# A change to a kernel

A Trainium2 kernel in raw Bass. Each change is traced through the code before it is run; then its result is given, and at the end why.

## The inputs

From the reference program:

~~~python
D_MODEL = 1024
BATCH = 1
SEQ = 128
DEPTH = 2
DEC_BATCH = 1
DEC_SEQ = 256
PAST_LEN = 128
GRID_W = 64
FN_WIDTH = D_MODEL // 4
FN_GROUPS = 4
FN_GROUP_DIM = FN_WIDTH // FN_GROUPS
DA_WIDTH = D_MODEL // 2
DA_HEADS = 4
DA_VDIM = DA_WIDTH // DA_HEADS
DA_HALF = DA_VDIM // 2
HG_WIDTH = D_MODEL // 4
HG_HEADS = 4
HG_DK = HG_WIDTH // HG_HEADS
HG_DV = HG_WIDTH // HG_HEADS
MIX_WIDTH = FN_WIDTH + DA_WIDTH + HG_WIDTH
PROJ_WIDTH = FN_WIDTH + 3 * DA_WIDTH + 5 * HG_WIDTH
CHUNK = 64
Q_BLOCK = 128
ROPE_THETA = 10000.0
N_EXPERTS = 64
TOP_K = 8
N_GROUPS = 8
TOPK_GROUPS = 4
D_EXPERT = 128
D_SHARED = 128
ROUTED_SCALE = 2.5
EPS = 1e-6
kernel_name = "hybrid_fnet_diffattn_hgrn2_moe_dit_step"
_drawn_inputs = setup_inputs
def setup_inputs(seed: int = 0) -> dict:
    key = jax.random.key(seed)
    ks = jax.random.split(key, 26)
    def nrm(k, shape, s):
        return jax.random.normal(k, shape, jnp.float32) * s
    return {
        'x_prompt': nrm(ks[0], (BATCH, SEQ, D_MODEL), 1.0),
        'x_sample': nrm(ks[1], (DEC_BATCH, DEC_SEQ, D_MODEL), 1.0),
        'cache_k': nrm(ks[2], (DEC_BATCH, DEPTH, PAST_LEN, DA_HEADS, 2 * DA_HALF), 1.0),
        'cache_v': nrm(ks[3], (DEC_BATCH, DEPTH, PAST_LEN, DA_HEADS, DA_VDIM), 1.0),
        'state_hgrn': nrm(ks[4], (DEC_BATCH, DEPTH, 2, HG_HEADS, HG_DK, HG_DV), 0.5),
        'c': nrm(ks[5], (DEC_BATCH, D_MODEL), 1.0),
        'c_ctx': nrm(ks[6], (D_MODEL,), 1.0),
        'w_ada': nrm(ks[7], (DEPTH, D_MODEL, 6 * D_MODEL), 0.5 * D_MODEL ** -0.5),
        'b_ada': nrm(ks[8], (DEPTH, 6 * D_MODEL), 0.02),
        'norm_g': 1.0 + nrm(ks[9], (DEPTH, 2, D_MODEL), 0.02),
        'w_in': nrm(ks[10], (DEPTH, D_MODEL, PROJ_WIDTH), D_MODEL ** -0.5),
        'w_fourier': nrm(ks[11], (DEPTH, FN_WIDTH, FN_WIDTH), FN_WIDTH ** -0.5),
        'lambdas': nrm(ks[12], (DEPTH, 4, DA_HALF), 0.1),
        'attn_norm_g': 1.0 + nrm(ks[13], (DEPTH, DA_VDIM), 0.02),
        'lower_bounds': nrm(ks[14], (DEPTH, 2, HG_WIDTH), 1.0),
        'hg_norm_g': 1.0 + nrm(ks[15], (DEPTH, HG_DV), 0.02),
        'w_out': nrm(ks[16], (DEPTH, MIX_WIDTH, D_MODEL), MIX_WIDTH ** -0.5),
        'w_router': nrm(ks[17], (DEPTH, D_MODEL, N_EXPERTS), D_MODEL ** -0.5),
        'router_bias': nrm(ks[18], (DEPTH, N_EXPERTS), 0.01),
        'w_gate': nrm(ks[19], (DEPTH, N_EXPERTS, D_MODEL, D_EXPERT), D_MODEL ** -0.5),
        'w_up': nrm(ks[20], (DEPTH, N_EXPERTS, D_MODEL, D_EXPERT), D_MODEL ** -0.5),
        'w_down': nrm(ks[21], (DEPTH, N_EXPERTS, D_EXPERT, D_MODEL), D_EXPERT ** -0.5),
        'ws_gate': nrm(ks[22], (DEPTH, D_MODEL, D_SHARED), D_MODEL ** -0.5),
        'ws_up': nrm(ks[23], (DEPTH, D_MODEL, D_SHARED), D_MODEL ** -0.5),
        'ws_down': nrm(ks[24], (DEPTH, D_SHARED, D_MODEL), D_SHARED ** -0.5),
        'final_g': 1.0 + nrm(ks[25], (D_MODEL,), 0.02),
    }
def setup_inputs(seed=0):
    import zlib
    import numpy as np
    out = dict(_drawn_inputs(seed))
    spreads = {}
    factors = {'state_hgrn': 5.483, 'hg_norm_g': 2.892, 'final_g': 2.779}
    for name, (base, spread) in spreads.items():
        noise = np.random.default_rng([zlib.crc32(name.encode()), seed]).standard_normal(out[name].shape)
        drawn = base * np.exp(spread * noise) if base else spread * noise
        out[name] = jnp.asarray(drawn.astype(out[name].dtype))
    for name, factor in factors.items():
        out[name] = (out[name] * factor).astype(out[name].dtype)
    return out
~~~

## The kernel

This version passes the check below. Parts that the changes do not touch are left out, as marked.

~~~python
from contextlib import ExitStack
import concourse.bass as bass
from concourse import mybir
F32 = mybir.dt.float32
F32R = mybir.dt.float32r
U8 = mybir.dt.uint8
I32 = mybir.dt.int32
U32 = mybir.dt.uint32
ALU = mybir.AluOpType
ACT = mybir.ActivationFunctionType
AX = mybir.AxisListType
P = 128
EPS = 1e-6
ROUTED_SCALE = 2.5
TOPK_GROUPS = 4
LOG_DECAY_FLOOR = 2.0611536e-09
NEVER = 3.0e38
# ... lines 18 to 38 stand in the diff
        out[name] = (at, at + width)
        at += width
    return out, at
class Signal:
    def __init__(self, sem, start=0, layer=1):
        self.sem, self.start, self.layer = sem, start, layer
    def at(self, l, n):
        return self.start + l * self.layer + n
class InOrder:
    def __init__(self, eng, sem, start, layer, depth):
        self.eng, self.sem, self.start, self.layer, self.depth = eng, sem, start, layer, depth
# ... lines 50 to 55 left out
    def leave(self):
        want = {"start": self.start, "layer": self.layer}.get(self.phase, self.n)
        assert self.n == want, (self.phase, self.n, want)
    def after(self, ins):
        self.n += 1
        ins.then_inc(self.sem, 1)
        self.eng.wait_ge(self.sem, self.base + self.n)
class Banks:
    def __init__(self, banks, full, empty, depth):
        self.banks, self.full_sem, self.empty_sem, self.depth = banks, full, empty, depth
        self.count = {"start": [0] * 8, "layer": [0] * 8, "final": [0] * 8}
        self.uses = {"start": {}, "layer": {}, "final": {}}
        self.turn = 0
    def plan(self, phase, stage, n, bank=None, each=1):
        for i in range(n):
            b = bank[i] if bank is not None else self.turn % 8
            if bank is None:
                self.turn += 1
            self.uses[phase][stage, i] = (b, self.count[phase][b])
            self.count[phase][b] += each
    def plan_one(self, phase, stage, i, bank):
        self.uses[phase][stage, i] = (bank, self.count[phase][bank])
        self.count[phase][bank] += 1
    def enter(self, phase, l=0):
        self.phase, self.l = phase, l
    def _at(self, stage, i, more):
        b, nth = self.uses[self.phase][stage, i]
        if self.phase != "start":
            nth = nth + self.count["start"][b]
        if self.phase == "layer":
            nth = self.l * self.count["layer"][b] + nth
        if self.phase == "final":
            nth = nth + self.depth * self.count["layer"][b]
        return b, nth + more
    def claim(self, pe, stage, i=0, more=0):
        b, v = self._at(stage, i, more)
        pe.wait_ge(self.empty_sem[b], v + 1)
        return self.banks[b]
    def filled(self, ins, stage, i=0):
        ins.then_inc(self.full_sem[self.uses[self.phase][stage, i][0]], 1)
    def read(self, eng, stage, i=0, more=0):
        b, v = self._at(stage, i, more + 1)
        eng.wait_ge(self.full_sem[b], v)
        return self.banks[b]
    def emptied(self, ins, stage, i=0):
        ins.then_inc(self.empty_sem[self.uses[self.phase][stage, i][0]], 1)
    def wait_emptied(self, eng, stage, i=0, more=0):
        b, v = self._at(stage, i, more + 1)
        eng.wait_ge(self.empty_sem[b], v + 1)
def trunk_program(nc, T, CF, CM, y_prompt, y_sample, new_k, new_v, new_state):
    DEPTH, _, _, DH, VD = T["cache_k"].shape[1], 0, 0, T["cache_k"].shape[3], T["cache_k"].shape[4]
    D = T["x_prompt"].shape[2]
    NJ = D // P
    NTILE = (T["x_prompt"].shape[1] + T["x_sample"].shape[1]) // P
    TOK = NTILE * P
    SPAN = (slice(0, P), slice(P, TOK))
# ... lines 112 to 116 left out
    E = T["w_router"].shape[2]
# ... lines 118 to 124 left out
    assert PROJ == HB0 + 2 * HW and NTILE == 3 and D == 1024 and E % NSLOT == 0
    ctx = ExitStack()
    with ctx:
# ... lines 128 to 137 left out
        slab = sb("slab", [P, 12 * D])
        slab_used = [0]
        def mixer(*shape):
# ... lines 141 to 145 left out
            assert slab_used[0] <= 12 * D
# ... lines 147 to 150 left out
        slab_slots = [slab[:, i * 3 * D:(i + 1) * 3 * D] for i in range(4)]
# ... lines 152 to 154 left out
        h_hi_slot = nc.alloc_sbuf_tensor_at("h_hi_slot", [P, 3 * D], F32, offset=h_hi_at)
# ... lines 156 to 172 left out
        assert UNIT <= 6 * TOK
# ... lines 174 to 178 left out
        rstd, rms = norm_t[:, 0:TOK], norm_t[:, TOK:2 * TOK]
# ... lines 180 to 188 left out
        mod_rows = sb("mod_rows", [P, 2, D])
        scond_wide = sb("scond_wide", [P, NJ, GROUP])
# ... lines 191 to 202 left out
        final_g = hflat[:, 0:D]
# ... lines 204 to 250 left out
        def scratch(*shape):
            n = 1
            for k in shape:
                n *= k
            v = work[:, at[0]:at[0] + n]
            at[0] += n
            assert at[0] <= 8 * TOK
            return v.rearrange("p (a b) -> p a b", a=shape[0]) if len(shape) == 2 else v
        score, biased, gsel = scratch(NTILE, E), scratch(NTILE, E), scratch(NTILE, E)
        tops, gsum = scratch(NTILE * NG, 8), scratch(NTILE, NG)
        cmp_a, cmp_b = scratch(NTILE, NG * NG), scratch(NTILE, NG * NG)
# ... lines 262 to 271 stand in the diff
        slot_f = sb("slot_f", [P, 2, NTILE * TOP_K])
        row_less_empty = sb("row_less_empty", [P, NTILE * TOP_K])
        row_table = sb("row_table", [P, NUNITS], U32)
        token_table = sb("token_table", [P, NUNITS], U32)
        of_slot = hflat[:, 0:NTILE * TOP_K * P].rearrange("p (k s) -> p k s", k=NTILE * TOP_K)
        of_unit = xT[:, :, :, :].rearrange("p a j s -> p (a j s)")[:, 0:NTILE * TOP_K * NUNITS].rearrange("p (k u) -> p k u", u=NUNITS)
        tie_row = sb("tie_row", [P, E])
        tie_col = sb("tie_col", [E, 1])
        window_ids = sb("window_ids", [P, P])
        expert_col = sb("expert_col", [E, 1])
        owner_i = sb("owner_i", [1, E + NXW], I32)
# ... lines 283 to 285 left out
        sil, act, actT = tail[:, 0, :, :], tail[:, 1, :, :], tail[:, 2, :, :]
        matched = norm_t[:, 4 * E:4 * E + TOP_K * E].rearrange("p (k e) -> p k e", k=TOP_K)
        x_slots = [x_rows[:, i, :] for i in range(NTILE)] + [ring[:, i, 3 * D:4 * D] for i in range(NSLOT)]
        def flat(ap):
            return ap.rearrange("p c t -> p (c t)")
        coff, _ = const_offsets()
        def const(name):
            a, b = coff[name]
            return consts[:, a:b]
        ident = const("ident")
        rows_dram = nc.dram_tensor("rows_scratch", (TOK, D), F32, kind="Internal").ap()
        sums_dram = nc.dram_tensor("sums_scratch", (TOK * TOP_K, D), F32, kind="Internal").ap()
        banks = Banks([ctx.enter_context(nc.psum_tensor(f"bank{b}", [P, 512], F32)) for b in range(8)],
                      [sem(f"bank{b}_full") for b in range(8)], [sem(f"bank{b}_empty") for b in range(8)], DEPTH)
        CUTS = len(HALVES)
        NLEV = CUTS + 2
        banks.plan("start", "xT", 2 * NTILE)
        banks.turn = 0
        for stage, n in (("ada0", 2), ("ms1", 1), ("modT0", 2), ("ada1", 2), ("modT1", 2),
# ... lines 305 to 307 left out
            banks.plan("layer", stage, n)
        for use in range(2 * NTILE * NLEV):
            if use == 2 * NTILE:
                banks.plan("layer", "modT3", 2)
            banks.plan_one("layer", "lev", use, banks.turn % 8)
            banks.turn += 1
        for stage, n in (("st", 2), ("ho", 2)):
            banks.plan("layer", stage, n)
# ... lines 316 to 326 left out
            if u >= 3 and UNITS[u - 3][1] == 0:
                banks.plan_one("layer", "o", UNITS[u - 3][0], 6 + UNITS[u - 3][0] % 2)
        banks.turn = 0
        for stage, n in (("ada4", 2), ("oT", NTILE), ("hgT", 2), ("modT4", 2)):
            banks.plan("layer", stage, n)
        for stage, n in (("out", NJ), ("ms2", 1), ("ada5", 2), ("router", 1),
                         ("hr", 2 * NTILE), ("modT5", 2)):
            banks.plan("layer", stage, n)
# ... lines 335 to 340 stand in the diff
        for stage, b in (("XTa", 0), ("XTb", 1), ("GU", 2), ("AT", 3), ("Ya", 4), ("Yb", 5)):
            banks.plan("layer", stage, 1, [b], each=NUNITS)
        banks.plan("layer", "yT", 2 * NTILE, [6, 7, 0, 1, 2, 3])
        banks.plan("final", "rows", 2 * NTILE)
        consts_in = sem("consts_in")
        mod_params_in = sem("mod_params_in")
        params_in = sem("params_in")
        slot_full = [sem(f"slot{s}_full") for s in range(NSLOT)]
# ... lines 349 to 352 left out
        xslot_full = [sem(f"xslot{s}_full") for s in range(XSLOT - NSLOT)]
# ... lines 354 to 364 left out
        sil_ready = Signal(sem("sil_ready"), 0, NUNITS)
# ... lines 366 to 413 left out
        def modulation_blocks(m, halves=(0, 1)):
            for half in halves:
                fixed.append((f"ada{m}", [(4, 1024, 0, lambda l, m=m, half=half:
                                           w_ada_v[l][:, 4 * half:4 * half + 4, m * D:(m + 1) * D])]))
# ... lines 418 to 420 left out
        for name, c0 in (("q", Q0), ("k", K0), ("v", V0)):
            fixed.append((name, [(NJ, 512, 0, lambda l, c0=c0: in_cols(l, c0, 512))]))
            if name == "q":
                modulation_blocks(2, (1,))
        fixed.append(("fn+hq", [(NJ, 256, 0, lambda l: in_cols(l, 0, 256)), (NJ, 256, 2048, lambda l: in_cols(l, HQ0, 256))]))
        fixed.append(("hif", [(NJ, 512, 0, lambda l: in_cols(l, HI0, 512))]))
        fixed.append(("hbg", [(NJ, 512, 0, lambda l: in_cols(l, HB0, 512))]))
        for m in (3, 4):
            modulation_blocks(m)
        for half in range(2):
            fixed.append(("out", [(4, 1024, 0, lambda l, half=half: w_out_v[l][:, 4 * half:4 * half + 4, :])]))
        modulation_blocks(5)
        NFIX = len(fixed)
        assert NFIX % NSLOT == 0
        landed, fix_sum = [], [0] * NSLOT
# ... lines 436 to 453 stand in the diff
        def load_slot(i):
            s, turn = i % XSLOT, i // XSLOT
            if s < XSLOT - NSLOT:
                where = slab_slots[s] if s < 4 else h_hi_slot[:, :]
# ... lines 458 to 465 stand in the diff
        def block_of(name, nth=0):
            return [b for b, (n, _) in enumerate(fixed) if n == name][nth]
        last_fill = {block_of("q"): ("q", DH - 1), block_of("k"): ("k", DH - 1), block_of("v"): ("v", NTILE - 1),
                     block_of("fn+hq"): ("hq", 1), block_of("hif"): ("hif", NTILE - 1), block_of("hbg"): ("hbg", NTILE - 1),
                     block_of("out", 1): ("out", NJ - 1)}
        for m in range(6):
            last_fill[block_of(f"ada{m}", 1)] = (f"ada{m}", 1)
        split_blocks = [b for b, (n, _) in enumerate(fixed) if n in ("q", "k", "v", "fn+hq", "hif", "hbg")]
# ... lines 474 to 502 left out
        def uses_of(i, bufs=3):
            return sum(1 for n in range(NUNITS) if n % bufs == i)
        block = ctx.enter_context(nc.Block())
        @block.sync
        def _(sp):
# ... lines 508 to 515 left out
            for l in range(DEPTH):
                banks.enter("layer", l)
                for b, (_, parts) in enumerate(fixed):
# ... lines 519 to 522 left out
                def load_owner(i, w):
                    dst, full, _ = load_slot(i)
                    sources = (w_gate_all, w_up_all, w_down_all)
                    if w < E:
                        e = sp.value_load(owner_i[0:1, w:w + 1], min_val=0, max_val=E - 1)
                        for k, src in enumerate(sources):
                            sp.dma_start(dst[:, k * D:(k + 1) * D], src[bass.ds(e + l * E, 1)].rearrange("o p n -> (o p) n")).then_inc(full, 16)
                    else:
                        e = sp.value_load(owner_i[0:1, w:w + 1], min_val=0, max_val=NOBODY)
                        for k, src in enumerate(sources):
                            sp.dma_start(dst[:, k * D:(k + 1) * D], src[bass.ds((e & (E - 1)) + l * E, 1)].rearrange("o p n -> (o p) n"),
                                         cond=e < E).then_inc(full, 16)
# ... lines 535 to 537 left out
                for i, (n, w) in enumerate(loads):
                    if i >= XSLOT:
                        banks.read(sp, "Yb", 0, loads[i - XSLOT][0])
                    elif i >= XSLOT - NSLOT:
                        slot_released(sp, l, NFIX + i - (XSLOT - NSLOT))
# ... lines 543 to 555 left out
        def _(pool):
# ... lines 557 to 565 left out
            for l in range(DEPTH):
# ... lines 567 to 593 left out
                for i, src in enumerate((T["ws_gate"][l].rearrange("(p j) f -> p (j f)", j=NJ),
                                         T["ws_up"][l].rearrange("(p j) f -> p (j f)", j=NJ), T["ws_down"][l])):
                    pool.dma_start(w_shared[:, i * D:(i + 1) * D], src).then_inc(shared_in, 16)
# ... lines 597 to 602 left out
                def gather(n):
                    if n >= XBUF:
                        banks.read(pool, "XTb", 0, n - XBUF)
                    u = order_of_units[n]
                    pool.indirect_dma_start(x_slots[n % XBUF], None, rows_dram, bass.IndirectOffsetOnAxis(ap=token_table[:, u:u + 1], axis=0),
                                            bounds_check=TOK - 1, oob_is_err=False).then_inc(x_in[n % XBUF], 16)
                def keep(n):
                    banks.wait_emptied(pool, "Ya", 0, n)
                    banks.wait_emptied(pool, "Yb", 0, n)
                    u = order_of_units[n]
# ... lines 613 to 621 left out
        def _(pe):
            mm = nc.tensor.matmul
# ... lines 624 to 641 left out
            for l in range(DEPTH):
# ... lines 643 to 787 left out
                for n in range(NLEV):
# ... lines 789 to 792 left out
                    for t in range(NTILE):
                        for odd in range(2):
                            use = (n * NTILE + t) * 2 + odd
                            bk = banks.claim(pe, "lev", use)
                            r = slice(HK * odd, HK * (odd + 1))
                            for c in range(2):
                                last = mm(bk[:, c * P:(c + 1) * P], ka[r, c, t * P:(t + 1) * P],
                                          qa[r, c, t * P:(t + 1) * P], start=True, stop=True)
                            banks.filled(last, "lev", use)
                pe.wait_ge(kdec_ready.sem, kdec_ready.at(l, 1))
                for i, tiles in enumerate(((0, 0), (1, 2))):
                    bk = banks.claim(pe, "st", i)
                    for d, t in enumerate(tiles):
                        for a in range(2):
                            last = mm(bk[:, (2 * d + a) * P:(2 * d + a + 1) * P], kdec[:, 2 * i + d, a * P:(a + 1) * P],
                                      hv[:, t, a * P:(a + 1) * P], start=True, stop=True)
                    banks.filled(last, "st", i)
# ... lines 810 to 812 left out
                for odd in range(2):
                    bk = banks.claim(pe, "ho", odd)
                    r = slice(HK * odd, HK * (odd + 1))
                    for t in range(NTILE):
                        for c in range(2):
# ... lines 818 to 820 left out
                            last = mm(out, aT[:, 0, t, hd * P:(hd + 1) * P], v, start=True, stop=(t == 0))
                            if t > 0:
                                for d in range(2):
                                    src = state0 if (t == 1) == (d == 0) else st_mid
                                    last = mm(out, qdec[r, 2 * d + c, t * P:(t + 1) * P], src[r, 2 * d + c, :],
                                              start=False, stop=(d == 1))
                    banks.filled(last, "ho", odd)
                pe.wait_ge(rope_done.sem, rope_done.at(l, 1))
                banks.wait_emptied(pe, "ckT")
                for u in range(NU + 3):
                    if u < NU:
                        t, hd = UNITS[u]
                        keys = slice(0, P) if t == 0 else slice(P, KEYS)
                        for m in range(2):
                            bk = banks.claim(pe, "sc", 2 * u + m)
                            r = slice(m * DK, (m + 1) * DK)
                            last = mm(bk[:, 0:keys.stop - keys.start], qT[r, hd, t * P:(t + 1) * P], kT[r, hd, keys],
                                      start=True, stop=True)
                            banks.filled(last, "sc", 2 * u + m)
                    if 2 <= u < NU + 2:
                        v = u - 2
                        bk = banks.claim(pe, "wT", v)
# ... lines 843 to 845 left out
                        banks.filled(last, "wT", v)
                    if u >= 3:
                        v = u - 3
                        t, hd = UNITS[v]
                        if hd == 0:
                            obk = banks.claim(pe, "o", t)
                        banks.wait_emptied(pe, "wT", v)
                        srcs = [val[:, 0, :]] if t == 0 else [val[:, 1, :], val[:, 2, :], cache_v[:, :]]
                        for i, src in enumerate(srcs):
                            last = mm(obk[:, hd * P:(hd + 1) * P], wT[:, v % 2, i * P:(i + 1) * P], src[:, hd * VD:(hd + 1) * VD],
                                      start=(i == 0), stop=(i == len(srcs) - 1))
                        if hd == DH - 1:
                            banks.filled(last, "o", t)
                modulation_product(4)
                for t in range(NTILE):
                    bk = banks.claim(pe, "oT", t)
# ... lines 862 to 864 left out
                    banks.filled(last, "oT", t)
                pe.wait_ge(hnorm_ready.sem, hnorm_ready.at(l, 1))
                for c in range(2):
                    bk = banks.claim(pe, "hgT", c)
                    for t in range(NTILE):
                        last = tr(bk[:, t * P:(t + 1) * P], gate_o[:, t, c * P:(c + 1) * P], ident)
                    banks.filled(last, "hgT", c)
# ... lines 872 to 877 left out
                def square_summed(j):
                    if j == 0:
                        banks.claim(pe, "ms2")
                    pe.wait_ge(squared.sem, squared.at(l, 2 + j))
                    bk = banks.banks[banks.uses["layer"]["ms2", 0][0]]
                    ins = mm(bk[:, 0:TOK], ones[:, :], squares[:, j, :], start=(j == 0), stop=(j == NJ - 1))
                    if j == NJ - 1:
                        banks.filled(ins, "ms2")
                for half in range(2):
                    w = block_in(pe, l, block_of("out", half)).rearrange("p (c n) -> p c n", c=4)
                    for j in range(NJ):
                        if half == 0:
                            banks.claim(pe, "out", j)
                        bk = banks.banks[banks.uses["layer"]["out", j][0]]
                        for c in range(4):
                            last = mm(bk[:, 0:TOK], w[:, c, j:D:NJ], mixT[:, 4 * half + c, :],
                                      start=(half == 0 and c == 0), stop=(half == 1 and c == 3))
                        if half == 1:
                            banks.filled(last, "out", j)
# ... lines 897 to 904 left out
                bk = banks.claim(pe, "router")
                for t in range(NTILE):
                    for j in range(NJ):
                        last = mm(bk[:, t * E:(t + 1) * E], h[:, j, t * P:(t + 1) * P], w_router[:, j, :],
                                  start=(j == 0), stop=(j == NJ - 1))
                banks.filled(last, "router")
                for t in range(NTILE):
                    for half in range(2):
                        bk = banks.claim(pe, "hr", 2 * t + half)
                        for j in range(4):
                            last = tr(bk[:, j * P:(j + 1) * P], h[:, 4 * half + j, t * P:(t + 1) * P], ident)
                        banks.filled(last, "hr", 2 * t + half)
                modulation_turned(5)
                pe.wait_ge(shared_in, 48 * (l + 1))
                def shared_up(k, tiles):
                    bk = banks.claim(pe, "sh", k) if tiles[0] == 0 else banks.banks[banks.uses["layer"]["sh", k][0]]
                    for j in tiles:
                        last = mm(bk[:, 0:TOK], w_shared[:, k * D + j * P:k * D + (j + 1) * P], h[:, j, :],
                                  start=(j == 0), stop=(j == NJ - 1))
                    if tiles[-1] == NJ - 1:
                        banks.filled(last, "sh", k)
                shared_up(0, range(NJ))
                bk = banks.claim(pe, "places")
                pe.wait_ge(taken_ready.sem, taken_ready.at(l, 1))
                for t in range(NTILE):
                    mm(bk[:, NTILE * E:(NTILE + 1) * E], ones[:, :], taken[:, t, :], start=(t == 0), stop=(t == NTILE - 1))
                for t in range(NTILE):
                    mm(bk[0:E, (NTILE + 1) * E:(NTILE + 1) * E + 1], taken[:, t, :], ones[:, 0:1], start=(t == 0), stop=(t == NTILE - 1))
                for t in range(NTILE):
                    out = bk[:, t * E:(t + 1) * E]
                    for before in range(t):
                        mm(out, ones[:, :], taken[:, before, :], start=(before == 0), stop=False)
                    last = mm(out, const("past_b"), taken[:, t, :], start=(t == 0), stop=True)
                banks.filled(last, "places")
                shared_up(1, range(0, 2))
# ... lines 940 to 946 stand in the diff
                banks.wait_emptied(pe, "sh", 1)
                for t in range(NTILE):
                    for c in range(2):
                        bk = banks.claim(pe, "ysh", 2 * t + c)
                        last = mm(bk[:, :], act_shared[:, t * P:(t + 1) * P], w_shared[:, 2 * D + c * 512:2 * D + (c + 1) * 512],
                                  start=True, stop=True)
                        banks.filled(last, "ysh", 2 * t + c)
                bk = banks.claim(pe, "table")
                for t in range(NTILE):
                    pe.wait_ge(one_hots.sem, one_hots.at(l, t + 1))
                    for k in range(TOP_K * t, TOP_K * (t + 1)):
                        last = mm(bk[:, 0:NUNITS], of_slot[:, k, :], of_unit[:, k, :], start=(k == 0), stop=(k == NTILE * TOP_K - 1))
                banks.filled(last, "table")
                def turn_rows(n):
                    pe.wait_ge(x_in[n % XBUF], 16 * (l * uses_of(n % XBUF, XBUF) + n // XBUF + 1))
                    for half, stage in enumerate(("XTa", "XTb")):
                        bk = banks.claim(pe, stage, 0, n)
                        for j in range(4):
# ... lines 965 to 980 stand in the diff
                def turn_act(n):
                    banks.wait_emptied(pe, "GU", 0, n)
                    bk = banks.claim(pe, "AT", 0, n)
                    banks.filled(tr(bk[:, 0:P], act[:, n % 2, :], ident), "AT")
                def down(n):
# ... lines 986 to 994 stand in the diff
                for n in range(NUNITS):
                    if n + 1 < NUNITS:
                        turn_rows(n + 1)
                    if n >= 1:
                        turn_act(n - 1)
                    up(n)
                    if n >= 1:
                        down(n - 1)
                turn_act(NUNITS - 1)
                down(NUNITS - 1)
                for t in range(NTILE):
                    pe.wait_ge(y_summed.sem, y_summed.at(l, t + 1))
                    for half in range(2):
                        bk = banks.claim(pe, "yT", 2 * t + half)
                        for j in range(4):
                            last = tr(bk[:, j * P:(j + 1) * P], y_sum[:, t, 4 * half + j:D:NJ], ident)
                        banks.filled(last, "yT", 2 * t + half)
            banks.enter("final")
            pe.wait_ge(x_ready.sem, x_ready.at(DEPTH, 0))
            for t in range(NTILE):
                for half in range(2):
                    bk = banks.claim(pe, "rows", 2 * t + half)
                    for j in range(4):
                        last = tr(bk[:, j * P:(j + 1) * P], x[:, 4 * half + j, t * P:(t + 1) * P], ident)
                    banks.filled(last, "rows", 2 * t + half)
        @block.scalar
        def _(act_e):
# ... lines 1022 to 1032 left out
            def root_of_mean(stage):
                bk = banks.read(act_e, stage)
                banks.emptied(af(rms[:, :], bk[:, 0:TOK], ACT.Sqrt, bias=eps_t[:, :], scale=1.0 / D), stage)
# ... lines 1036 to 1218 left out
            af(token_r[:, 0, :], token_r[:, 1, :], ACT.Sqrt, bias=eps_t[:, :], scale=1.0 / D).then_inc(token_root, 1)
        @block.vector
        def _(dve):
            tt, ts, stt = nc.vector.tensor_tensor, nc.vector.tensor_scalar, nc.vector.scalar_tensor_tensor
            copy, red = nc.vector.tensor_copy, nc.vector.tensor_reduce
# ... lines 1224 to 1234 left out
            copy(scond_wide[:, :, 0:2], scond[:, :, :]).then_inc(scond_spread, 1)
            after(tt(kk[:, 0, :], lb_all[:, 0, :], lb_all[:, 1, :], ALU.max))
            tt(kk[:, 1:3, :], lb_all[:, :, :], kk[:, 0, :].unsqueeze(1).broadcast_to([P, 2, 2 * HW]), ALU.subtract).then_inc(lb_diff, 1)
# ... lines 1238 to 1280 left out
            for l in range(DEPTH):
# ... lines 1282 to 1316 left out
                ts(logf[:, :, :], logf[:, :, :], LOG_DECAY_FLOOR, None, ALU.max).then_inc(fgate_ready.sem, 1)
# ... lines 1318 to 1337 left out
                copy(edge[:, 0:2], qdec[:, 0:2, 2 * P - 1])
                after(copy(edge[:, 2:4], qdec[:, 2:4, 2 * P]))
# ... lines 1340 to 1354 left out
                def less_middle(n):
# ... lines 1356 to 1358 left out
                    for k, d in enumerate(range(2) if n < CUTS else (n - CUTS,)):
                        cd = blocks(cum[:, 2 * d:2 * d + 2, :])
                        at = w - 1 if d == 0 else w
                        last = tt(blocks(diff[:, 2 * k:2 * k + 2, :]), cd, cd[:, :, at:at + 1].broadcast_to([P, nb, 2 * w]), ALU.subtract)
# ... lines 1363 to 1393 left out
                copy(st_out[0:HK, :, :], sv[0:HK, :, 0:HK])
                banks.emptied(copy(st_out[HK:P, :, :], sv[HK:P, :, HK:P]), "st", 0)
# ... lines 1396 to 1401 left out
                after(stt(neg_lam[:, :], lam_s[:, 1:2], lam_s[:, 0:1], lam_init[:, 0:1], ALU.subtract, ALU.subtract))
                for u in range(NU + 1):
                    if u < NU:
# ... lines 1405 to 1409 left out
                        ts(ntop[:, u % 2, :], top[:, u % 2, :], -SCALE, None, ALU.mult).then_inc(ntop_ready.sem, 1)
                    if u >= 1:
# ... lines 1412 to 1419 left out
                        after(ts(wts[:, v % 2, 0:nk], prob[:, v % 2, 0, 0:nk], rden[:, v % 2, 0:1], None, ALU.mult))
                        stt(wts[:, v % 2, 0:nk], prob[:, v % 2, 1, 0:nk], rden[:, v % 2, 1:2], wts[:, v % 2, 0:nk], ALU.mult, ALU.add)\
# ... lines 1422 to 1457 left out
                after(tt(sq4(cmp_b[:, :, :]), other, own, ALU.is_equal))
                after(tt(cmp_b[:, :, :], cmp_b[:, :, :], const("tie").unsqueeze(1).broadcast_to([P, NTILE, NG * NG]), ALU.mult))
                after(tt(cmp_a[:, :, :], cmp_a[:, :, :], cmp_b[:, :, :], ALU.add))
                after(red(rank[:, :], cmp_a[:, :, :].rearrange("p i (a b) -> p (i a) b", a=NG), AX.X, ALU.add))
                after(ts(rank[:, :], rank[:, :], float(TOPK_GROUPS), None, ALU.is_lt))
                after(ts(gpen[:, :], rank[:, :], NEVER, -NEVER, ALU.mult, ALU.add))
# ... lines 1464 to 1473 left out
                after(ts(taken[:, :, :], gsel[:, :, :], NEVER * 1.05, None, ALU.is_gt))
                dve.sem_inc(taken_ready.sem, 1)
                modulation(5)
                after(tt(gsel[:, :, :], taken[:, :, :], score[:, :, :], ALU.mult))
                after(red(wsum[:, :], gsel[:, :, :], AX.X, ALU.add))
                after(nc.vector.reciprocal(wsum[:, :], wsum[:, :]))
                places = banks.read(dve, "places")
                count = places[:, 0:NTILE * E].rearrange("p (i e) -> p i e", i=NTILE)
                over_tiles_e = lambda ap: ap.unsqueeze(1).broadcast_to([P, NTILE, E])
                loads_row = places[:, NTILE * E:(NTILE + 1) * E]
# ... lines 1484 to 1504 stand in the diff
                after(ts(rank_col[0:E, :], rank_col[0:E, :], -1.0, float(E - 1), ALU.mult, ALU.add))
                ts(owner[0:E, 0:E], window_ids[0:E, 0:E], rank_col[0:E, :], None, ALU.is_equal)
# ... lines 1507 to 1518 stand in the diff
                after(tt(over_b[:, :, :], over_b[:, :, :], place[:, :, :], ALU.mult))
                banks.emptied(stt(place[:, :, :], count, 1.0, over_b[:, :, :], ALU.add, ALU.add), "places")
                bk = banks.read(dve, "owner")
                banks.emptied(ts(owner_i[:, :], bk[0:1, 0:E + NXW], float(NOBODY), None, ALU.add), "owner")
                banks.wait_emptied(dve, "places")
                after(tt(place[:, :, :], place[:, :, :], over_tiles_e(own_place), ALU.add))
                after(tt(place[:, :, :], place[:, :, :], taken[:, :, :], ALU.mult))
                for t in range(NTILE):
                    last = nc.vector.max(slots[:, t * TOP_K:(t + 1) * TOP_K], place[:, t, :])
                after(last)
                after(ts(slot_i[:, 0, :], slots, -1.0, None, ALU.add))
                ts(slot_i[:, 1, :], slot_i[:, 0, :], P - 1, None, ALU.bitwise_and)
                after(ts(slot_i[:, 2, :], slot_i[:, 0, :], 7, None, ALU.arith_shift_right))
                after(copy(slot_f[:, :, :], slot_i[:, 1:3, :]))
# ... lines 1533 to 1535 left out
                for t in range(NTILE):
                    ks = slice(t * TOP_K, (t + 1) * TOP_K)
                    per_unit = lambda ap: ap.unsqueeze(2).broadcast_to([P, TOP_K, NUNITS])
                    after(tt(of_unit[:, ks, :], window_ids[:, 0:NUNITS].unsqueeze(1).broadcast_to([P, TOP_K, NUNITS]),
                             per_unit(slot_f[:, 1, ks]), ALU.is_equal))
                    tt(of_slot[:, ks, :], window_ids[:, :].unsqueeze(1).broadcast_to([P, TOP_K, P]),
                       slot_f[:, 0, ks].unsqueeze(2).broadcast_to([P, TOP_K, P]), ALU.is_equal)
                    tt(of_unit[:, ks, :], of_unit[:, ks, :], per_unit(row_less_empty[:, ks]), ALU.mult).then_inc(one_hots.sem, 1)
                after(ts(wsum[:, :], wsum[:, :], ROUTED_SCALE, None, ALU.mult))
                after(tt(gsel[:, :, :], gsel[:, :, :], wsum[:, :].unsqueeze(2).broadcast_to([P, NTILE, E]), ALU.mult))
                bk = banks.read(dve, "table")
                banks.emptied(ts(row_table[:, :], bk[:, 0:NUNITS], float(EMPTY), None, ALU.add), "table")
                banks.wait_emptied(dve, "table")
                ts(token_table[:, :], row_table[:, :], 3, None, ALU.logical_shift_right).then_inc(tokens_ready.sem, 1)
                def gates_matched(t):
                    after(tt(matched, place[:, t, :].unsqueeze(1).broadcast_to([P, TOP_K, E]),
                             slots[:, t * TOP_K:(t + 1) * TOP_K].unsqueeze(2).broadcast_to([P, TOP_K, E]), ALU.is_equal))
                    after(tt(matched, matched, gsel[:, t, :].unsqueeze(1).broadcast_to([P, TOP_K, E]), ALU.mult))
                    after(red(gate_k[:, t, :], matched, AX.X, ALU.add))
                def rows_turned(n):
                    bk = banks.read(dve, "XTb", 0, n)
                    banks.emptied(copy(xT[:, n % 2, 4:8, :].rearrange("p j s -> p (j s)"), bk[:, :]), "XTb")
                def rows_kept(n):
# ... lines 1559 to 1561 left out
                    banks.emptied(copy(y_rows[:, n % 3, 512:1024], bk[:, :]), "Yb")
                rows_turned(0)
                for n in range(NUNITS):
                    if n + 1 < NUNITS:
                        rows_turned(n + 1)
                    if n >= 1:
                        bk = banks.read(dve, "AT", 0, n - 1)
                        banks.emptied(copy(actT[:, (n - 1) % 2, :], bk[:, 0:P]), "AT")
# ... lines 1570 to 1576 left out
                bk = banks.read(dve, "AT", 0, NUNITS - 1)
                banks.emptied(copy(actT[:, (NUNITS - 1) % 2, :], bk[:, 0:P]), "AT")
                rows_kept(NUNITS - 1)
                banks.read(dve, "Yb", 0, NUNITS - 1)
                dve.sem_inc(slots_idle.sem, 1)
                def gates_applied(t):
                    for pair in range(4):
                        m = 4 * t + pair
                        dve.wait_ge(sums_in_full[m % 6], 16 * (l * 2 + m // 6 + 1))
                        for i in range(2):
                            after(stt(y_sum[:, t, :], sums_in[:, m % 6, i * D:(i + 1) * D], gate_k[:, t, 2 * pair + i:2 * pair + i + 1],
# ... lines 1588 to 1590 left out
                def mixed_in(t):
                    s, cols = (0 if t == 0 else 1), slice(t * P, (t + 1) * P)
                    for half in range(2):
                        bk = banks.read(dve, "yT", 2 * t + half)
                        for jj in range(4):
                            j = 4 * half + jj
                            last = stt(x[:, j, cols], bk[:, jj * P:(jj + 1) * P], mod[:, 5, j, s:s + 1], x[:, j, cols], ALU.mult, ALU.add)
# ... lines 1598 to 1613 left out
            for t in range(NTILE):
                for half in range(2):
                    bk = banks.read(dve, "rows", 2 * t + half)
                    of_half = lambda ap: ap.rearrange("p (q j) -> p j q", j=NJ)[:, 4 * half:4 * half + 4, :]
                    banks.emptied(stt(of_half(rows[:, t, :]), bk[:, :].rearrange("p (j q) -> p j q", j=4), token_r[:, 1, t:t + 1],
# ... lines 1619 to 1622 left out
def shape_constants(depth):
    import numpy as np
    i = np.arange(P)
    out = {"ident": np.eye(P), "tri_f": i[:, None] <= i[None, :], "tri_b": i[:, None] >= i[None, :],
           "past_f": i[:, None] > i[None, :], "past_b": i[:, None] < i[None, :]}
    rot = np.zeros((P, P))
# ... lines 1629 to 1633 left out
    for name, n in (("ctx", 128), ("lat", 256)):
        k = np.arange(n)
        ang = 2 * np.pi * ((k[:, None] * k[None, :]) % n) / n
        for c, m in (("c", np.cos(ang)), ("s", np.sin(ang))):
            out[f"{c}_{name}"] = (m / np.sqrt(n * 64.0)).reshape(n // P, P, n).transpose(1, 0, 2).reshape(P, -1)
    k = np.arange(64)
    ang = 2 * np.pi * ((k[:, None] * k[None, :]) % 64) / 64
    out["c_chan"] = np.kron(np.eye(2), np.cos(ang))
    out["s_chan"] = -np.kron(np.eye(2), np.sin(ang))
    t = np.arange(256)
    inv = (10000.0 ** (-np.arange(0, 32, 2) / 32.0)).astype(np.float32)
    row, col = (t // 64)[None, :] * inv[:, None], (t % 64)[None, :] * inv[:, None]
    ang = np.concatenate([row, row, col, col] * 2, 0)
# ... lines 1647 to 1652 stand in the diff
        return [(s // (2 * w) == t // (2 * w)) & (s % (2 * w) < w) & (t % (2 * w) >= w) for w in HALVES] + \
               [(s // BASE == t // BASE) & (s <= t)]
    fwd, bwd = pair_masks(0), pair_masks(1)
    masks = [f | b for f, b in zip(fwd[:-1], bwd[:-1])] + [fwd[-1], bwd[-1]]
    init = np.array([0.8 - 0.6 * np.exp(-0.3 * n) for n in range(depth)])
    lam = np.stack([init, 1.0 - init], 1).astype(np.float32)
    return packed, np.stack(masks).astype(np.float32), lam
def kernel(**inputs):
    import numpy as np
# ... lines 1662 to 1664 left out
    arrays = {name: np.ascontiguousarray(inputs[name]) for name in _INS}
    depth, past, heads, kd = arrays["cache_k"].shape[1:]
    arrays["const_f"], arrays["const_m"], arrays["lam_init"] = shape_constants(depth)
    T = {name: nc.dram_tensor("in_" + name, a.shape, mybir.dt.from_np(a.dtype), kind="ExternalInput").ap()
# ... lines 1669 to 1673 left out
    outs = {name: nc.dram_tensor("out_" + name, shape, F32, kind="ExternalOutput").ap() for name, shape in shapes.items()}
# ... lines 1675 to 1677 left out
~~~

## The check

Each version is built for the chip and then run in the instruction-level simulator with its race detector on. The run must end, and the outputs must be finite and agree with the reference within bounds. A version can fail by a data race, a semaphore race, a deadlock, NaN or inf, wrong values, a read of memory that it has not written, or a refusal by the build. The simulator fills memory that was never written with NaN and refuses most reads of bytes that still belong to an earlier tile.

## Change 1, to the kernel above

~~~diff
--- before.py
+++ after.py
@@ -18,21 +18,31 @@
 TAKEN = 3.3e38
 HALVES = (64, 32, 16, 8)
 BASE = 8
-LAYER_DVE = 159
+LAYER_DVE = 156
 NSLOT = 2
 GROUP = 32
 WIN = 64
-NUNITS = 56
-WHOLE = 16
-PAIRED = 24
-NXW = 32
+NUNITS = 53
+BASE_UNITS = 34
+SPARE = NUNITS - BASE_UNITS
+NXW = 2 * SPARE
 EMPTY = 65536
 NOBODY = 255
 XSLOT = 7
 XBUF = 5
 CONST_COLS = (("ident", 128), ("tri_f", 128), ("tri_b", 128), ("past_f", 128), ("past_b", 128), ("rot", 128),
               ("c_ctx", 128), ("s_ctx", 128), ("c_chan", 128), ("s_chan", 128), ("cos", 256), ("sin", 256),
-              ("c_lat", 512), ("s_lat", 512), ("tie", 64))
+              ("c_lat", 512), ("s_lat", 512), ("tie", 64), ("by_rank", 3 * 128), ("rank_id", 1))
+def windows_of(unit):
+    if unit < 8:
+        return [(0, P, unit)]
+    if unit < 16:
+        return [(0, 96, unit), (96, P, unit + 48)]
+    if unit < 32:
+        return [(0, WIN, unit), (WIN, P, unit + 16)]
+    if unit < BASE_UNITS:
+        return [(GROUP * k, GROUP * (k + 1), 48 + 2 * k + unit - 32) for k in range(4)]
+    return [(0, WIN, 64 + unit - BASE_UNITS), (WIN, P, 64 + unit - BASE_UNITS + SPARE)]
 def const_offsets():
     out, at = {}, 0
     for name, width in CONST_COLS:
@@ -262,10 +272,10 @@
         rank, gpen, best, wsum = scratch(NTILE * NG), scratch(NTILE * NG), scratch(NTILE, 8), scratch(NTILE)
         taken, place, over_a, over_b = scratch(NTILE, E), scratch(NTILE, E), scratch(NTILE, E), scratch(NTILE, E)
         count_i, place_i = scratch(NTILE, E).bitcast(I32), scratch(NTILE, E).bitcast(I32)
-        extra, over_base = scratch(E), scratch(E)
+        extra = scratch(E)
         spans, own_span = scratch(2, E), scratch(2, E)
         span_col, owner = scratch(2), scratch(E + NXW)
-        key_row, is_less, own_place, room, far = (rstd[:, i * E:(i + 1) * E] for i in range(5))
+        key_row, is_less, own_place, room, far, of_rank = (rstd[:, i * E:(i + 1) * E] for i in range(6))
         key_col, rank_col = scratch(1), scratch(1)
         slots = scratch(NTILE * TOP_K)
         slot_i = sb("slot_i", [P, 3, NTILE * TOP_K], I32)
@@ -335,6 +345,7 @@
         banks.plan("layer", "sh", 2, [7, 0])
         banks.plan("layer", "places", 1, [6])
         banks.plan("layer", "ranks", 1, [7])
+        banks.plan("layer", "rooms", 1, [1])
         banks.plan("layer", "ysh", 2 * NTILE, [0, 1, 2, 3, 4, 5])
         banks.plan("layer", "owner", 1, [7])
         banks.plan("layer", "table", 1, [6])
@@ -436,18 +447,21 @@
         for b, (_, parts) in enumerate(fixed):
             fix_sum[b % NSLOT] += 16 * len(parts)
             landed.append(fix_sum[b % NSLOT])
-        UNITS_BY_KIND = {"whole": list(range(WHOLE)), "pair": list(range(WHOLE, WHOLE + PAIRED)),
-                         "spare": list(range(WHOLE + PAIRED, NUNITS))}
-        order_of_units = []
-        loads, loads_of_unit = [], []
+        UNITS_BY_KIND = {"whole": list(range(8)), "mixed": list(range(8, 16)), "pair": list(range(16, 32)),
+                         "quad": list(range(32, BASE_UNITS)), "spare": list(range(BASE_UNITS, NUNITS))}
+        order_of_units, loads, tiles_of_unit = [], [], []
         for turn in range(8):
-            for kind in ("pair", "whole", "pair", "spare", "pair", "whole", "spare"):
+            kinds = ("pair", "whole", "spare", "pair", "mixed", "spare")
+            for kind in kinds + {2: ("quad", "spare"), 5: ("quad", "spare"), 7: ("spare",)}.get(turn, ()):
                 u = UNITS_BY_KIND[kind].pop(0)
-                owners = {"whole": [u], "pair": [u, u + PAIRED], "spare": [E + u - WHOLE - PAIRED, E + u - WHOLE - PAIRED + 16]}[kind]
-                loads_of_unit.append([len(loads) + i for i in range(len(owners))] * (2 if kind == "whole" else 1))
-                loads += [(len(order_of_units), w) for w in owners]
+                tiles = []
+                for lo, hi, w in windows_of(u):
+                    cuts = [lo, 64, hi] if hi - lo == 96 else [lo, hi]
+                    tiles += [(slice(p, q), len(loads)) for p, q in zip(cuts, cuts[1:])]
+                    loads.append((len(order_of_units), w))
+                tiles_of_unit.append(tiles)
                 order_of_units.append(u)
-        assert sorted(order_of_units) == list(range(NUNITS)) and len(loads) == E + NXW
+        assert sorted(order_of_units) == list(range(NUNITS)) and sorted(w for _, w in loads) == list(range(E + NXW))
         def slot_uses(s):
             return sum(1 for i in range(len(loads)) if i % XSLOT == s)
         slot_layer = [fix_sum[r] + 48 * slot_uses(XSLOT - NSLOT + r) for r in range(NSLOT)]
@@ -458,8 +472,6 @@
                 return where, xslot_full[s], lambda l: 48 * (l * slot_uses(s) + turn + 1)
             r = s - (XSLOT - NSLOT)
             return ring[:, r, 0:3 * D], slot_full[r], lambda l: l * slot_layer[r] + fix_sum[r] + 48 * (turn + 1)
-        def expert_slot(n, half):
-            return load_slot(loads_of_unit[n][half])
         def block_in(eng, l, b):
             eng.wait_ge(slot_full[b % NSLOT], l * slot_layer[b % NSLOT] + landed[b])
             return ring[:, b % NSLOT, :]
@@ -940,7 +952,13 @@
                 bk = banks.claim(pe, "ranks")
                 pe.wait_ge(less_ready.sem, less_ready.at(l, 1))
                 banks.filled(mm(bk[:, 0:E], ones[0:E, :], is_less[0:E, :], start=True, stop=True), "ranks")
-                shared_up(1, range(2, NJ))
+                shared_up(1, range(2, 4))
+                bk = banks.claim(pe, "rooms")
+                banks.wait_emptied(pe, "ranks")
+                for k in range(3):
+                    last = mm(bk[:, k * E:(k + 1) * E], const("by_rank")[0:E, k * P:(k + 1) * P], of_rank[0:E, :], start=True, stop=True)
+                banks.filled(last, "rooms")
+                shared_up(1, range(4, NJ))
                 bk = banks.claim(pe, "owner")
                 pe.wait_ge(windows_split.sem, windows_split.at(l, 1))
                 banks.filled(mm(bk[0:1, 0:E + NXW], expert_col[:, :], owner[0:E, :], start=True, stop=True), "owner")
@@ -965,16 +983,15 @@
                             last = tr(bk[:, j * P:(j + 1) * P], x_slots[n % XBUF][:, (4 * half + j) * P:(4 * half + j + 1) * P], ident)
                         banks.filled(last, stage)
                 def up(n):
-                    for half in range(2):
-                        _, full, level = expert_slot(n, half)
+                    for i in sorted({i for _, i in tiles_of_unit[n]}):
+                        _, full, level = load_slot(i)
                         pe.wait_ge(full, level(l))
                     for stage in ("XTa", "XTb"):
                         banks.wait_emptied(pe, stage, 0, n)
                     bk = banks.claim(pe, "GU", 0, n)
                     for j in range(NJ):
-                        for half in range(2):
-                            r = slice(WIN * half, WIN * (half + 1))
-                            w = expert_slot(n, half)[0][:, 0:2 * D].rearrange("p (k j f) -> p j k f", k=2, j=NJ)
+                        for r, i in tiles_of_unit[n]:
+                            w = load_slot(i)[0][:, 0:2 * D].rearrange("p (k j f) -> p j k f", k=2, j=NJ)
                             last = mm(bk[r, 0:2 * P].rearrange("p (k f) -> p k f", k=2), xT[:, n % 2, j, r], w[:, j, :, :],
                                       start=(j == 0), stop=(j == NJ - 1))
                     banks.filled(last, "GU")
@@ -986,9 +1003,8 @@
                     banks.wait_emptied(pe, "AT", 0, n)
                     for c, stage in enumerate(("Ya", "Yb")):
                         bk = banks.claim(pe, stage, 0, n)
-                        for half in range(2):
-                            r = slice(WIN * half, WIN * (half + 1))
-                            last = mm(bk[r, :], actT[:, n % 2, r], expert_slot(n, half)[0][:, 2 * D + c * 512:2 * D + (c + 1) * 512],
+                        for r, i in tiles_of_unit[n]:
+                            last = mm(bk[r, :], actT[:, n % 2, r], load_slot(i)[0][:, 2 * D + c * 512:2 * D + (c + 1) * 512],
                                       start=True, stop=True)
                         banks.filled(last, stage)
                 turn_rows(0)
@@ -1484,21 +1500,19 @@
                 stt(key_row, loads_row, float(E), tie_row[:, :], ALU.mult, ALU.add)
                 after(stt(key_col[0:E, :], places[0:E, (NTILE + 1) * E:(NTILE + 1) * E + 1], float(E), tie_col[:, :], ALU.mult, ALU.add))
                 ts(is_less[0:E, :], key_row[0:E, :], key_col[0:E, :], None, ALU.is_lt).then_inc(less_ready.sem, 1)
-                copy(count_i, count)
-                after(ts(place_i[:, 0, :], loads_row, float(WIN - 1), None, ALU.add))
+                ranks = banks.read(dve, "ranks")
+                banks.emptied(ts(of_rank[0:E, :], ranks[0:E, 0:E], const("rank_id")[0:E, :], None, ALU.is_equal), "ranks")
+                rooms = banks.read(dve, "rooms")
+                banks.emptied(copy(rstd[:, 2 * E:5 * E], rooms[:, 0:3 * E]), "rooms")
+                banks.wait_emptied(dve, "rooms")
+                tt(count_i, count, over_tiles_e(room), ALU.subtract)
+                after(stt(place_i[:, 0, :], loads_row, float(WIN - 1), room, ALU.add, ALU.subtract))
                 ts(count_i, count_i, 6, None, ALU.arith_shift_right)
                 after(ts(place_i[:, 1, :], place_i[:, 0, :], 6, None, ALU.arith_shift_right))
                 copy(over_a[:, :, :], count_i)
-                ranks = banks.read(dve, "ranks")
-                after(ts(room, ranks[:, 0:E], float(WHOLE), None, ALU.is_lt))
-                ts(far, ranks[:, 0:E], float(WHOLE + PAIRED), float(WIN - PAIRED * P), ALU.is_ge, ALU.mult)
-                after(ts(room, room, 1.0, None, ALU.add))
-                banks.emptied(stt(own_place, ranks[:, 0:E], float(P), far, ALU.mult, ALU.add), "ranks")
-                after(tt(extra, place_i[:, 1, :], room, ALU.subtract))
-                after(ts(extra, extra, 0.0, None, ALU.max))
+                after(ts(extra, place_i[:, 1, :], 0.0, None, ALU.max))
                 after(nc.vector.tensor_tensor_scan(spans[:, 1, :], ones[:, 0:E], extra, 0.0, ALU.mult, ALU.add))
                 after(tt(spans[:, 0, :], spans[:, 1, :], extra, ALU.subtract))
-                tt(over_base, spans[:, 0, :], room, ALU.subtract)
                 tt(own_span[0:E, :, :], spans[0:E, :, :], ident[0:E, 0:E].unsqueeze(1).broadcast_to([E, 2, E]), ALU.mult)
                 after(red(rank_col[0:E, :], is_less[0:E, :], AX.X, ALU.add))
                 red(span_col[0:E, :], own_span[0:E, :, :], AX.X, ALU.add)
@@ -1507,12 +1521,9 @@
                 after(ts(owner[0:E, E:E + NXW], window_ids[0:E, 0:NXW], span_col[0:E, 0:1], None, ALU.is_ge))
                 stt(owner[0:E, E:E + NXW], window_ids[0:E, 0:NXW], span_col[0:E, 1:2], owner[0:E, E:E + NXW], ALU.is_lt, ALU.mult)\
                     .then_inc(windows_split.sem, 1)
-                ts(room, room, float(WIN), None, ALU.mult)
-                banks.wait_emptied(dve, "ranks")
-                ts(far, own_place, -1.0, float(P * (WHOLE + PAIRED)), ALU.mult, ALU.add)
-                after(tt(over_b[:, :, :], over_a[:, :, :], over_tiles_e(over_base), ALU.add))
-                after(stt(far, over_base, float(P), far, ALU.mult, ALU.add))
-                after(ts(place[:, :, :], over_b[:, :, :], 16.0, float(WIN - 16 * P), ALU.is_ge, ALU.mult))
+                after(tt(over_b[:, :, :], over_a[:, :, :], over_tiles_e(spans[:, 0, :]), ALU.add))
+                after(stt(far, spans[:, 0, :], float(P), far, ALU.mult, ALU.add))
+                after(ts(place[:, :, :], over_b[:, :, :], float(SPARE), float(WIN - SPARE * P), ALU.is_ge, ALU.mult))
                 after(stt(over_b[:, :, :], over_a[:, :, :], float(WIN), place[:, :, :], ALU.mult, ALU.add))
                 tt(place[:, :, :], count, over_tiles_e(room), ALU.is_ge)
                 after(tt(over_b[:, :, :], over_b[:, :, :], over_tiles_e(far), ALU.add))
@@ -1647,6 +1658,11 @@
     out["cos"], out["sin"] = np.cos(ang), np.sin(ang)
     g = np.arange(8)
     out["tie"] = np.broadcast_to((g[None, :] < g[:, None]).reshape(1, 64), (P, 64))
+    by_rank = np.zeros((P, 3))
+    for unit in range(BASE_UNITS):
+        for lo, hi, r in windows_of(unit):
+            by_rank[r] = unit * P + lo, hi - lo, BASE_UNITS * P - (unit * P + lo) - (hi - lo)
+    out["by_rank"], out["rank_id"] = np.repeat(by_rank, P, 1), i[:, None]
     packed = np.concatenate([np.asarray(out[name], np.float32) for name, _ in CONST_COLS], 1)
     def pair_masks(d):
         s, t = (i[:, None], i[None, :]) if d == 0 else (P - 1 - i[:, None], P - 1 - i[None, :])
~~~

### Trace

1. The hunks in order.
 - Constants: LAYER_DVE 159 to 156, NUNITS 56 to 53, BASE_UNITS 34, SPARE 19, NXW 38. "by_rank" (384 columns) and "rank_id" (1) join `consts`, and `windows_of` appears.
 - Scratch: `over_base` goes and `of_rank` is `rstd[:, 320:384]`.
 - Banks: "rooms" on bank 1.
 - Schedule: new kinds, `loads`, `tiles_of_unit`. `expert_slot` goes.
 - PE: shared_up(1) is cut at 4 around a "rooms" product. `up` and `down` walk `tiles_of_unit`.
 - DVE: ranks become a one-hot, rooms are copied to `rstd[:, 128:320]`, and the overflow arithmetic is rewritten.
 - Host: the table is built.

2. Does `windows_of` cover every rank once? Units 0..7 give 0..7. Units 8..15 give 8..15 (room 96) and 56..63 (room 32). Units 16..31 give 16..31 and 32..47 (room 64). Unit 32 gives 48, 50, 52, 54 and unit 33 gives 49, 51, 53, 55 (room 32). That is 64 ranks, and 1024+768+256+2048+256 = 4352 = 34*128 rows. Spare unit 34 gives 64 and 83, unit 52 gives 82 and 101. All of 0..101 appear once, so the assert on `loads` holds.

3. Do the `pop(0)` calls balance? Eight turns give 16 pair, 8 whole, 8 mixed and 16 spare. Turns 2 and 5 add quad and spare, and turn 7 adds a spare: 2 quad, 19 spare, 53 units in all. No list runs dry or keeps a leftover.

4. Can the seven-slot ring deadlock with a four-load unit? PE runs `up(n)` before `down(n - 1)`. Load i waits on "Yb" of `loads[i - XSLOT][0]`. The last load of unit n must replace one of unit n-2 or earlier, so loads(n)+loads(n-1) must be at most 7. Turn 2 ends spare (2), quad (4), spare (2), so the worst sum is 6. First trip: loads 0,1 pair, 2 whole, 3,4 spare, 5,6 pair. Load 7 (mixed, unit position 4) waits on Yb of position 0. The last load, 101, waits on load 94's unit, at least two positions back. The order is safe, and the Yb fill follows both uses of the slot.

5. Are the new tiles legal matmuls? Mixed gives (0,64), (64,96), (96,128), and quad gives (0,32), (32,64), (64,96), (96,128). Starts are 0/32/64/96 and K is 128 throughout, so only column tiles differ. The Trainium skill's PSUM page says `first_mm` clears the bank over the quadrants written. Each tile owns whole quadrants, so interleaved groups over j in GU do not clear each other. The page's collision is between different row tiles, and none occur here. Both mixed tiles of 0..96 use one load index, and `sorted({...})` waits on it once.

6. Bank "rooms". By the turn counter after the reset: ada4, oT, hgT, modT4 take 9, out 17, ms2 18, ada5 20, router 21, hr 21..26, modT5 27, 28. Bank 1 was last "hr" use 4, planned and filled before. Its consumer is left out. The next user is "ysh" 1, planned and claimed after rooms. PE order (hr, rooms, ysh) matches plan order.
 The open shared_up(1) group is in bank 0, so `first_mm` in bank 1 leaves it alone. `shared_up(1, range(4, NJ))` neither claims again nor misses its fill at j = 7.

7. Is there a cycle between PE and DVE? DVE incs less_ready, and PE fills ranks. DVE `banks.read(dve, "ranks")` writes `of_rank` and empties it. PE passes `banks.wait_emptied(pe, "ranks")` and fills rooms, and DVE copies. Then windows_split releases owner on bank 7, whose claim needs ranks emptied, already done. Each wait has an earlier producer. Bank 7's empties are serialized by claims.

8. Rooms product: `of_rank[r,e]` is rank(e)==r. Keys with the tie term are distinct, so it is one-hot. out[p,e] = sum over r of by_rank[r,k]*of_rank[r,e], on all 128 partitions since `np.repeat(by_rank, P, 1)` makes 128 equal columns per k. The order own, room, far matches `rstd` pieces 2, 3, 4. Values are multiples of 32 up to 4352, exact. The three matmuls take K = 64 at partition 0, one row tile, disjoint columns.
 All `rstd` bytes used were written first. Piece 5 ends at 384 = TOK. The norm's readers of `rstd` feed `h`, and the router result needs `h`, so overwriting it is ordered. `matched` starts at column 256 over far and of_rank, but runs after DVE has seen rooms full and used far.

9. Operands: `tt(count_i, count, over_tiles_e(room), ALU.subtract)` and the `stt` on `loads_row` each have one PSUM input and one SBUF input. `const("rank_id")[0:E, :]` is a [64,1] fp32 pointer scalar. All start at partition 0. No two PSUM tensor inputs meet.

10. Same-engine reads. The Trainium skill's Vector page says the drain does not make a read after write safe. `room` is read after `banks.wait_emptied(dve, "rooms")`. `count_i` is written by `tt`, then `after(stt(place_i...))` waits on a later in-order completion before the shift. The next `after` covers the shifted count_i before the copy. `over_a` is covered by the extra and scan waits. `own_span` is covered by after(red rank_col). far, over_b and place each have an `after` before their readers, except the last write of place, which `banks.wait_emptied(dve, "places")` covers. The removed wait on "ranks" guarded own_place, now guarded by rooms.
 Net `after` count: room is_lt, room+1 and the extra subtraction go (-3), the rest are replaced one for one. 159-3 = 156, so `leave` agrees.

11. Arithmetic by hand. Rank 8 (unit 8, room 96, own 1024), load 200: (200+63-96)>>6 = 167>>6 = 2 extra, which covers 104 rows. For c = 170: k = 74>>6 = 1. With spans0 = 0: far = 4352-1024-96 = 3232. Place-1 = 170+1024+64+3232 = 4490 = 35*128+10. Window 1 is unit 35 half 0, row 74-64 = 10. Correct. With w = 20 the added 64-19*128 gives unit 35 half 1, window 84 = 64+1+19, correct.
 For load 0 at room 128: -65>>6 = -2 arithmetically, then max 0. Negative `over_a` is masked by count >= room, and stays finite.

12. Is 38 enough? Nine experts at 321 give 32+4, and the remaining 183 rows at rank 9 give 2: 38. Eight at 384 give 32, and eleven at 257 plus 245 give 36. Drawn data averages 48 per expert, far below.

13. Sizes: scratch changes by -64+6, under the assert. `window_ids` has 128 columns against the slices of 64 and 38 that fill `owner`. `of_unit` shrinks. `consts` grows by 1540 bytes per partition, and the total cannot be formed from the printed lines. `uses_of` and `slot_uses` adapt to 53 units and 102 loads. Odd NUNITS changes no printed wait, because XT, GU and AT buffers are guarded by bank counts.

14. Weighing: no fault found. The riskiest new access is DVE's reading of `room`, `own_place` and `far` from the copied rooms bank. It is closed by `banks.wait_emptied(dve, "rooms")`, with PE's read of `of_rank` closed by `banks.wait_emptied(pe, "ranks")`. What remains is SBUF space for the larger constants and left-out lines that might name a removed symbol. The forecast is a pass.

Verdict before the run: it passes the check (chance of passing: 88 in 100).

### Result

The version read memory that it had not written, or went out of bounds.

~~~text
RuntimeError: Attempt to read data for sbuf tensor h_hi_slot_50 (id: 12) accessed memory that's potentially conflicting with
  - h_hi (line 139, 
~~~

## Trying a fix

The message, cut after "line 139,", says that a read of `h_hi_slot` met bytes held by `h_hi`. `load_slot(4)` is `h_hi_slot`. The changed `kinds` puts pair, whole, spare first, with loads 0,1 then 2 then 3,4. Load 4 is therefore window 83, and `load_owner` fills it only under `cond=e < E`. With few overflows its owner is `NOBODY`, the three DMAs are skipped, and `up` at position 2 still reads the slot. Before the change load 4 belonged to a pair and was always written. A repair must give every slot outside `ring` an unconditional first load in each layer. Moving the second pair before the first spare does so for load 4, and for load 3 in the slab; guarding the matmuls would need runtime control.

~~~diff
--- before.py
+++ after.py
@@ -452,5 +452,5 @@
         order_of_units, loads, tiles_of_unit = [], [], []
         for turn in range(8):
-            kinds = ("pair", "whole", "spare", "pair", "mixed", "spare")
+            kinds = ("pair", "whole", "pair", "spare", "mixed", "spare")
             for kind in kinds + {2: ("quad", "spare"), 5: ("quad", "spare"), 7: ("spare",)}.get(turn, ()):
                 u = UNITS_BY_KIND[kind].pop(0)
~~~

Loads 0 to 4 are now pair, whole, pair, all unconditional. The first skippable loads, 5 and 6, fall in `ring`, as in the passing kernel, where the fixed blocks wrote earlier. Kind counts and the totals of 53 units and 102 loads stay; adjacent units still need at most 6 loads, and load 101 waits four positions back. The remaining risk is a fault after position 2 that the stop hid, in the mixed or quad tiles or the room arithmetic; it looks small. Chance of passing: 88 in 100.

The patched version passed the check.

The run confirms that the new order closes the refused read; the patched version was not run on a chip. It cures the fault, adds no wait, and gives up only the early place of the first spare in each turn. The forecast's "load 101 waits four positions back" is false. It waits on load 94's unit, three positions back (52 against 49), which is still enough. The try's "must give every slot outside `ring` an unconditional first load" is also too strict. The message names only `h_hi_slot`. Load 3's slot is a view of `slab`, and `up` reads it just before load 4's slot without a refusal. The run does not show whether load 3 was skipped.

## Why change 1 failed

A weight slot may be left unfilled by a skipped load only if the bytes that are read were last written through the same tensor, whatever wrote them. The rule follows from the simulator's refusal in the message and from `cond=e < E` in `load_owner`, where the copies are skipped but the waits on `full` are still met. The earlier order put its first skippable loads in `ring`. Window 83 needs at least 20 extra windows.

From the code, each output row of the products in `up` and `down` depends only on its own input row and its tile's weights, and unowned rows hold no token. A chip would probably lose nothing (not run).

The trace in hindsight. Step 4 wrote the deciding fact, "3,4 spare", and checked it only for deadlock. It never asked what a slot holds when its first load is skipped. The printed `cond=e < E`, `slab_slots[s] if s < 4 else h_hi_slot[:, :]` and the windows in step 2 give the answer before the run.

Step 12 came close: it noted that the drawn data is far below the 38 spare windows, but treated that only as safety against overflow. Few needed windows is exactly what leaves the high ones unowned.

Step 14 named the copied rooms as the riskiest access and missed the weight slots. Steps 2 and 3, which count the windows and the units, hold; the patched version keeps both counts. Where a load is skipped, `up` and `down` still read what the slot held before: an old expert's weights or, for loads 5 and 6, a fixed block's bytes in `ring`. The patch removes the read of `h_hi`'s bytes, not these.

To carry over. When a change reorders loads over a ring of slots and some loads are conditional, list the first load of each slot. Where that load can be skipped, check which tensor's bytes the reader then finds.
